# A change to a kernel

A Trainium2 kernel in raw Bass. Each change is traced through the code before it is run; then its result is given, and at the end why.

## The inputs

From the reference program:

~~~python
D_MODEL = 1024
BATCH = 1
SEQ = 1024
DEPTH = 1
D_MIX = D_MODEL
LRU_WIDTH = D_MIX // 2
LRU_BLOCKS = 8
LRU_BLOCK = LRU_WIDTH // LRU_BLOCKS
CONV_WIDTH = 4
LRU_C = 8.0
ATT_HEAD_DIM = 64
ATT_WIDTH = D_MIX - LRU_WIDTH
ATT_HEADS = ATT_WIDTH // (2 * ATT_HEAD_DIM)
ATT_V_DIM = 2 * ATT_HEAD_DIM
Q_BLOCK = 128
ROPE_THETA = 10000.0
D_FF = 4 * D_MODEL
NORM_EPS = 1e-6
IN_COLS = 2 * LRU_WIDTH + 3 * ATT_WIDTH
kernel_name = "hymba_style_rglru_diffattn_layer"
_drawn_inputs = setup_inputs
def setup_inputs(seed: int = 0) -> dict:
    key = jax.random.key(seed)
    ks = jax.random.split(key, 24)
    f32 = jnp.float32
    L = DEPTH
    def nrm(k, shape, scale):
        return jax.random.normal(k, shape, f32) * scale
    def gain(k, n):
        return 1.0 + 0.02 * jax.random.normal(k, (L, n), f32)
    u = jax.random.uniform(ks[10], (L, LRU_WIDTH), f32, 0.9, 0.999)
    a0 = u ** (1.0 / LRU_C)
    lru_lambda = jnp.log(a0) - jnp.log1p(-a0)
    return {
        "x": jax.random.normal(ks[0], (BATCH, SEQ, D_MODEL), f32),
        "norm_mix_pre": gain(ks[1], D_MODEL),
        "w_in": nrm(ks[2], (L, D_MODEL, IN_COLS), D_MODEL ** -0.5),
        "conv_w": nrm(ks[3], (L, CONV_WIDTH, LRU_WIDTH), CONV_WIDTH ** -0.5),
        "conv_b": nrm(ks[4], (L, LRU_WIDTH), 0.01),
        "w_gate_a": nrm(ks[5], (L, LRU_BLOCKS, LRU_BLOCK, LRU_BLOCK), LRU_BLOCK ** -0.5),
        "b_gate_a": nrm(ks[6], (L, LRU_WIDTH), 0.01),
        "w_gate_x": nrm(ks[7], (L, LRU_BLOCKS, LRU_BLOCK, LRU_BLOCK), LRU_BLOCK ** -0.5),
        "b_gate_x": nrm(ks[8], (L, LRU_WIDTH), 0.01),
        "lru_lambda": lru_lambda,
        "lambda_q1": nrm(ks[11], (L, ATT_HEAD_DIM), 0.1),
        "lambda_k1": nrm(ks[12], (L, ATT_HEAD_DIM), 0.1),
        "lambda_q2": nrm(ks[13], (L, ATT_HEAD_DIM), 0.1),
        "lambda_k2": nrm(ks[14], (L, ATT_HEAD_DIM), 0.1),
        "att_head_norm": gain(ks[15], ATT_V_DIM),
        "w_out": nrm(ks[16], (L, D_MIX, D_MODEL), D_MIX ** -0.5),
        "norm_mix_post": gain(ks[17], D_MODEL),
        "norm_mlp_pre": gain(ks[18], D_MODEL),
        "w_up": nrm(ks[19], (L, D_MODEL, D_FF), D_MODEL ** -0.5),
        "w_down": nrm(ks[20], (L, D_FF, D_MODEL), D_FF ** -0.5),
        "norm_mlp_post": gain(ks[21], D_MODEL),
    }
def setup_inputs(seed=0):
    import zlib
    import numpy as np
    out = dict(_drawn_inputs(seed))
    spreads = {}
    factors = {'b_gate_a': 64.0,
     'b_gate_x': 64.0,
     'att_head_norm': 4.179,
     'norm_mix_post': 10.267,
     'norm_mlp_pre': 40.568,
     'norm_mlp_post': 54.55,
     'conv_b': 5.164}
    for name, (base, spread) in spreads.items():
        noise = np.random.default_rng([zlib.crc32(name.encode()), seed]).standard_normal(out[name].shape)
        drawn = base * np.exp(spread * noise) if base else spread * noise
        out[name] = __import__('jax').numpy.asarray(drawn.astype(out[name].dtype))
    for name, factor in factors.items():
        out[name] = (out[name] * factor).astype(out[name].dtype)
    return out
~~~

## The kernel

This version passes the check below. Parts that the changes do not touch are left out, as marked.

~~~python
import math
from contextlib import ExitStack
import numpy as np
import concourse.bass as bass
from concourse import mybir
F32 = mybir.dt.float32
F32R = mybir.dt.float32r
ACT = mybir.ActivationFunctionType
ALU = mybir.AluOpType
AX = mybir.AxisListType
P = 128
D = 1024
T = 1024
KC = D // P
TT = T // P
HALF = 512
LRU = D // 2
LC = LRU // P
HEADS = 4
FF = 4 * D
TAPS = 4
EPS = 1e-6
LAM_INIT = 0.8 - 0.6 * math.exp(-0.3 * 0)
Q_SCALE = 64 ** -0.5
LRU_C = 8.0
GELU_A = 0.044715
GELU_S = 2.0 * math.sqrt(2.0 / math.pi)
MASKED = -1e30
N_LRU = 2 * LC
N_V = 4
N_QK = 2 * HEADS
N_OUT = 16
P_VA = N_LRU
P_VB = P_VA + N_V
P_QK = P_VB + N_V
P_OUT = P_QK + N_QK
P_UP = P_OUT + N_OUT
GROUPS = FF // (2 * P)
PIECES = P_UP + 4 * GROUPS
C_GPRE, C_GMLP = 0, KC
C_CONVW = 2 * KC
C_CONVB = C_CONVW + TAPS * LC
C_BA = C_CONVB + LC
C_BX = C_BA + LC
C_LAM = C_BX + LC
C_HEADG = C_LAM + LC
NCOLS = C_HEADG + 1
def build(nc, x, weights, gate_weights, columns, lam_rows, post_gains, rope, constants, out):
    with ExitStack() as ctx:
        ctx.enter_context(nc.allow_non_contiguous_dma(reason="small parameters"))
        base = (nc.sbuf_base + 63) // 64 * 64
        KB = 1024
        at_x = base
# ... lines 54 to 58 left out
        def sb(name, shape, dt, offset):
            return nc.alloc_sbuf_tensor_at(name, shape, dt, offset=offset)
        xh = sb("xh", [P, KC, T], F32R, at_x)
        xl = sb("xl", [P, KC, T], F32R, at_x + 32 * KB)
        yacc = [sb("yacc0", [P, 4, D], F32, at_x + 16 * KB), sb("yacc1", [P, 4, D], F32, at_x + 48 * KB)]
        x_b = yacc[0]
        hm_b = yacc[1]
        yh = sb("yh", [P, KC, T], F32R, at_y)
        yl = sb("yl", [P, KC, T], F32R, at_y + 32 * KB)
        u_t = sb("u_t", [P, LC, T], F32, at_y)
# ... lines 69 to 72 left out
        x_a = sb("x_a", [P, KC, T], F32, at_y)
        hm_a = sb("hm_a", [P, KC, T], F32, at_y + 32 * KB)
        x_sb = sb("x_sb", [P, TT, D], F32, at_v)
        v_t = sb("v_t", [P, TT, HALF], F32, at_v)
        h_sb = sb("h_sb", [P, TT, D], F32, at_v)
        raw = [sb(f"raw{s}", [P, D], F32, at_w + 4 * s * KB) for s in range(2)]
        wh = [sb(f"wh{s}", [P, D], F32R, at_w + (8 + 4 * s) * KB) for s in range(2)]
        wl = [sb(f"wl{s}", [P, D], F32R, at_w + (16 + 4 * s) * KB) for s in range(2)]
# ... lines 81 to 108 left out
        ident = small("ident", [P, P])
# ... lines 110 to 112 left out
        cols = small("cols", [P, NCOLS])
# ... lines 114 to 116 left out
        mean_sq = small("mean_sq", [P, 5, TT])
        var = small("var", [P, TT])
        root = small("root", [P, TT])
        t1 = small("t1", [P, TT])
        t2 = small("t2", [P, TT])
        rstd = small("rstd", [P, 4, TT])
# ... lines 123 to 136 left out
        pair = [ctx.enter_context(nc.psum_tensor(f"pair{j}", [P, 2 * HALF], F32)) for j in range(4)]
        def bank(b):
            return pair[b // 2][:, HALF * (b % 2):HALF * (b % 2) + HALF]
        def qk(n):
            return (u_t, xc_t)[n // 4][:, n % 4, :]
        def score_bank(s, m):
            b = HALF * (s % 2) if s % TT < 4 else 0
            return pair[m][:, b:]
        def sem(name):
            return ctx.enter_context(nc.semaphore(name))
# ... lines 147 to 150 left out
        raw_loaded = [sem(f"raw_loaded{s}") for s in range(2)]
        w_hi = sem("w_hi")
        w_lo = sem("w_lo")
        piece_used = sem("piece_used")
# ... lines 155 to 168 left out
        tr_done = sem("tr_done")
        tr_hi = sem("tr_hi")
        tr_lo = sem("tr_lo")
# ... lines 172 to 212 left out
        out_bank = sem("out_bank")
        y_copied = sem("y_copied")
        post_var = sem("post_var")
        post_root = sem("post_root")
        x_back = sem("x_back")
        y_scaled = sem("y_scaled")
        h_added = sem("h_added")
        g_post_loaded = sem("g_post_loaded")
        h_done = sem("h_done")
        h_squared = sem("h_squared")
        pre_var = sem("pre_var")
        pre_root = sem("pre_root")
        pre_rstd = sem("pre_rstd")
        hm_scaled = sem("hm_scaled")
        hm_scaled_v = sem("hm_scaled_v")
        acc_zero = sem("acc_zero")
        up_done = sem("up_done")
# ... lines 230 to 246 left out
        def mm3(pe, o, a_hi, a_lo, b_hi, b_lo, first, last):
            pe.matmul(o, a_hi, b_hi, start=first, stop=False)
            pe.matmul(o, a_hi, b_lo, start=False, stop=False)
            return pe.matmul(o, a_lo, b_hi, start=False, stop=last)
        def groups_upto(s):
            return sum(n % TT // 4 + 1 for n in range(s + 1))
        def last_pair(t):
            return (2 + t) % 4
# ... lines 255 to 257 left out
        UNITS = 2 * N_QK
        EARLY = 5
        steps = TT * HEADS
        def unit_bank(u):
            return bank(4 + u % 2 if u <= EARLY else 4)
        def unit_end(u):
            return 2 * (u - EARLY) + 1 if u > EARLY else 1
        MERGED = GROUPS - 2
        def used(p):
            def is_last(n):
                return (P_VA <= n < P_QK or n >= P_OUT) and (n - P_VA) % 4 == 3
            if P_QK <= p < P_OUT:
                return qk_bank, 2 * (p - P_QK) + 2
            quarters = sum(is_last(n) for n in range(p + 1))
            others = N_QK if p >= P_OUT else 0
            return (out_bank, 4 * quarters) if is_last(p) else (piece_used, p + 1 - quarters - others)
        def mixed_slot(k):
            return (k + LC) % KC
        def halves(ap):
            return ap.rearrange("p (a b) -> p a b", b=HALF)
        def tile_a(t_, t):
            return t_[:, 2 * t:2 * t + 2, HALF:T]
        def pieces_of(t):
            return t[:, :].rearrange("p (k c) -> p k c", c=P)
        @block.sync
        def _(sp):
# ... lines 284 to 304 left out
        def _(pool):
# ... lines 306 to 311 left out
            for c in range(LC):
                pool.wait_ge(mix_hi, c + 1)
                nc.gpsimd.tensor_tensor(xl[:, LC + c, :], gel[:, c, :], xh[:, LC + c, :].bitcast(F32),
                                        ALU.subtract).then_inc(lru_mixed, 1)
            pool.wait_ge(spread_done, 2 * HEADS)
            pool.dma_start(g_post[:, :], post_gains[0].partition_broadcast(P)).then_inc(g_post_loaded, 16)
            pool.wait_ge(mix_lo, HEADS)
            for t in range(TT // 2):
                pool.dma_start(tile_a(x_a, t), halves(x[0, P * t:P * t + P, :])).then_inc(x_back, 16)
            for half in range(2):
                if half == 1:
                    pool.wait_ge(out_bank, 3 * TT)
                    pool.dma_start(x_b[:, :, :], x[0, T // 2:T, :].rearrange("(t p) d -> p t d", p=P)
                                   ).then_inc(x_back, 16)
                for t in range(2):
                    pool.wait_ge(y_scaled, 4 * half + t + 1)
                    pool.wait_ge(x_back, 16 * (4 + half))
                    hv = halves(h_sb[:, 4 * half + t, :])
                    xv = halves(x_b[:, t, :]) if half else tile_a(x_a, t)
                    nc.gpsimd.tensor_tensor(hv, hv, xv, ALU.add).then_inc(h_added, 1)
            pool.wait_ge(h_done, 4)
            pool.wait_ge(h_added, 4)
            nc.gpsimd.memset(yacc[0][:, :, :], 0.0).then_inc(acc_zero, 1)
            pool.wait_ge(tr_done, 32)
            nc.gpsimd.memset(yacc[1][:, :, :], 0.0).then_inc(acc_zero, 1)
            for t in range(TT):
                d = slice(0, HALF) if t == TT - 1 else slice(0, D)
                pool.wait_ge(fin_scaled, t + 1)
                nc.gpsimd.tensor_tensor(h_sb[:, t, d], h_sb[:, t, d], yacc[t // 4][:, t % 4, d],
                                        ALU.add).then_inc(fin_done, 1)
        @block.tensor
        def _(pe):
            def transposes(tiles, b):
                for t in range(4):
                    mm = pe.transpose(bank(b)[:, P * t:P * t + P], tiles[t], ident[:, :])
                mm.then_inc(tr_done, 1)
            def feature_bank(slot, o, rh, rl, hf, split_from=None):
                tok = slice(HALF * hf, HALF * hf + HALF)
                for k in range(KC):
                    if split_from is not None:
                        pe.wait_ge(tr_lo, split_from + k + 1)
                    mm = mm3(pe, o, pieces_of(wh[slot])[:, k, :], pieces_of(wl[slot])[:, k, :],
                             rh[:, k, tok], rl[:, k, tok], k == 0, k == KC - 1)
                return mm
            def feature_piece(slot, out_pair, rh, rl):
                for hf in range(2):
                    yield feature_bank(slot, out_pair[:, HALF * hf:HALF * hf + HALF], rh, rl, hf)
            def token_piece(slot, j, tiles, bank0, copied=None, chunk=lambda k: k):
                for kk in range(2):
                    k = 2 * j + kk
                    w_cols = slice(HALF * kk, HALF * kk + HALF)
                    for n, t in enumerate(tiles):
                        tok = slice(P * t, P * t + P)
                        if k == 0 and copied is not None:
                            pe.wait_ge(copied[0], copied[1] + n + 1)
                        mm = mm3(pe, bank(bank0 + n), xh[:, chunk(k), tok], xl[:, chunk(k), tok], wh[slot][:, w_cols],
                                 wl[slot][:, w_cols], k == 0, k == KC - 1)
                        if k == KC - 1:
                            mm.then_inc(out_bank, 1)
                if j < KC // 2 - 1:
                    mm.then_inc(piece_used, 1)
# ... lines 373 to 505 left out
            def spread(h):
                pe.wait_ge(diag_done, h + 1)
                if h >= 2:
                    pe.wait_ge(o_norm, h - 1)
                for hf in range(2):
                    mm = pe.matmul(pair[2 + h % 2][:, HALF * hf:HALF * hf + HALF], ones[:, :],
                                   diag[:, h % 2, HALF * hf:HALF * hf + HALF], start=True, stop=True)
                    mm.then_inc(spread_done, 1)
            def hm_transposes(half, k):
                if half == 0:
                    tiles = [hm_a[:, 2 * t + k // 4, HALF + P * (k % 4):HALF + P * (k % 4) + P] for t in range(4)]
                else:
                    tiles = [hm_b[:, t, P * k:P * k + P] for t in range(4)]
                if k < 4:
                    pe.wait_ge(y_copied, 12 + 4 * half)
                else:
                    pe.wait_ge(tr_lo, 16 + 8 * half + k - 3)
                transposes(tiles, 4 * half + k % 4)
            for quarter in range(4):
                for j in range(4):
                    pe.wait_ge(w_lo, P_OUT + 4 * quarter + j + 1)
                    if quarter == 0:
                        if j < 2:
# ... lines 529 to 534 left out
                        if j == 2:
                            spread(2)
                            spread(3)
                    if quarter == 3 and j >= 2:
                        pe.wait_ge(hm_scaled, 4)
                        for k in range(4 * (j - 2), 4 * (j - 2) + 4):
                            hm_transposes(0, k)
                    token_piece(j % 2, j, range(4 * (quarter // 2), 4 * (quarter // 2) + 4), 4 * (quarter % 2),
                                (y_copied, 4 * quarter - 8) if quarter >= 2 else None, mixed_slot)
            def up(g2):
                for cc in range(2):
                    pe.wait_ge(w_lo, 2 * g2 + (P_UP - 2) + cc + 1)
                    for mm in feature_piece(cc, pair[cc], yh, yl):
                        mm.then_inc(up_done, 1)
            def up_waits(g2):
                pe.wait_ge(relu_done, 2 * g2)
            def down(g, par, wait_piece):
                pe.wait_ge(act_lo, 4 * g + 4)
                pe.wait_ge(w_lo, wait_piece)
                for t in range(TT):
                    if t >= 2 or not (isinstance(g, int) and g == 0):
                        pe.wait_ge(y_added, 8 * g + t - 1)
                    tok = slice(P * t, P * t + P)
                    for hf in range(2):
                        o = pair[2 + t % 2][:, HALF * hf:HALF * hf + HALF]
                        d = slice(HALF * hf, HALF * hf + HALF)
                        for cc in range(2):
                            a = 2 * par + cc
                            mm = mm3(pe, o, xh[:, a, tok], xl[:, a, tok], wdh[:, cc, d], wdl[:, cc, d], cc == 0,
                                     cc == 1)
                    mm.then_inc(down_done, 1)
# ... lines 566 to 596 left out
            for cc in range(2):
                pe.wait_ge(w_lo, P_UP + cc + 1)
                feature_bank(cc, bank(2 * cc), yh, yl, 0, 16).then_inc(up_done, 1)
            pe.wait_ge(hm_scaled, 6)
            pe.wait_ge(hm_scaled_v, 2)
            for k in range(KC):
                hm_transposes(1, k)
            for cc in range(2):
                feature_bank(cc, bank(2 * cc + 1), yh, yl, 1, 24).then_inc(up_done, 1)
            up_waits(2)
            up(2)
            down(0, 0, P_UP + 6)
# ... lines 609 to 622 left out
        def _(act):
            def hi(p, dst, slot_wait=None):
                s = slot_wait[2]
                act.wait_ge(raw_loaded[s], slot_wait[3])
                if slot_wait[0] is not None:
                    act.wait_ge(slot_wait[0], slot_wait[1])
                act.activation(dst, raw[s][:, :], ACT.Copy).then_inc(w_hi, 1)
            def hi_early(p):
                free = (None, None) if p < 2 else used(p - 2)
                hi(p, wh[p % 2][:, :], (*free, p % 2, 16 * (p // 2 + 1)))
# ... lines 633 to 649 left out
            def split_hi(n, dst, gain0, b):
                hf, k = divmod(n % 16, KC)
                act.wait_ge(tr_done, n + 1)
                act.activation(dst[:, k, HALF * hf:HALF * hf + HALF], bank(b), ACT.Copy,
                               scale=cols[:, gain0 + k:gain0 + k + 1]).then_inc(tr_hi, 1)
# ... lines 655 to 709 left out
            def v_copies(half):
                for t in range(4 * half, 4 * half + 4):
                    act.wait_ge(out_bank, t + 1)
                    act.activation(v_t[:, t, :], bank(t), ACT.Copy).then_inc(v_ready, 1)
# ... lines 714 to 787 left out
            for h in range(HEADS):
                if h % 2 == 0:
                    hi_early(P_OUT + 2 + h // 2)
                act.wait_ge(o_norm, h + 1)
                act.activation(xh[:, h, :], qk(2 * h), ACT.Copy).then_inc(mix_hi, 1)
            def roots(half, var_sem, root_sem):
                sl = slice(4 * half, 4 * half + 4)
                act.wait_ge(var_sem, half + 1)
                act.activation(root[:, sl], var[:, sl], ACT.Sqrt).then_inc(root_sem, 1)
            def copies(quarter):
                cols_ = slice(HALF * (quarter % 2), HALF * (quarter % 2) + HALF)
                for n in range(4):
                    t = 4 * (quarter // 2) + n
                    o = bank(4 * (quarter % 2) + n)
                    done = 4 * quarter + n
                    act.wait_ge(out_bank, TT + done + 1)
                    act.activation(h_sb[:, t, cols_], o, ACT.Copy)
                    if done >= 2:
                        act.wait_ge(y_copied, done - 1)
                    act.activation(junk[:, done % 2, 0:HALF], o, ACT.Square,
                                   accum_out=mean_sq[:, 4 if quarter % 2 else 1, t:t + 1]).then_inc(y_copied, 1)
            def h_squares(half, tiles):
                for t in tiles:
                    n = 4 * half + t
                    if t < 2:
                        act.wait_ge(h_added, 2 * half + t + 1)
                    else:
                        act.wait_ge(h_done, 2 * half + t - 1)
                    if n >= 2:
                        act.wait_ge(h_squared, n - 1)
                    act.wait_ge(y_copied, 8 * half + 8)
                    act.activation(junk[:, n % 2, :], h_sb[:, n, :], ACT.Square,
                                   accum_out=mean_sq[:, 2, n:n + 1]).then_inc(h_squared, 1)
            def hm_tiles(half):
                act.wait_ge(pre_rstd, half + 1)
                for t in range(2 if half else 4):
                    act.activation(halves(hm_b[:, t, :]) if half else tile_a(hm_a, t),
                                   halves(h_sb[:, 4 * half + t, :]), ACT.Copy,
                                   scale=rstd[:, 2, 4 * half + t:4 * half + t + 1]).then_inc(hm_scaled, 1)
            for quarter in range(2):
                p = P_OUT + 4 * quarter
                for j in range(4 if quarter == 0 else 2, 6):
                    hi_early(p + j)
# ... lines 831 to 833 left out
            roots(0, post_var, post_root)
            hi_early(p + 3)
            h_squares(0, (0, 1))
            hi_early(p + 4)
            h_squares(0, (2, 3))
            roots(0, pre_var, pre_root)
            hm_tiles(0)
            hi_early(p + 5)
            copies(2)
            p = P_OUT + 12
            hi_early(p + 2)
            for k in range(4):
                split_hi(16 + k, yh, C_GMLP, k)
            hi_early(p + 3)
            for k in range(4, KC):
                split_hi(16 + k, yh, C_GMLP, k % 4)
            hi_early(p + 4)
            copies(3)
            roots(1, post_var, post_root)
            hi_early(p + 5)
            h_squares(1, range(4))
            roots(1, pre_var, pre_root)
            hm_tiles(1)
            for k in range(KC):
                split_hi(24 + k, yh, C_GMLP, 4 + k % 4)
            def act_unit(g, par, cc, hf):
                first = isinstance(g, int) and g == 0
                n, slot = (2 * hf + cc, cc) if first else (4 * g + 2 * cc + hf, hf)
                act.wait_ge(up_done, n + 1)
                if not (first and hf == 0):
                    act.wait_ge(act_lo, n - 1)
                act.activation(relu[:, slot, :], bank(2 * cc + hf), ACT.Relu).then_inc(relu_done, 1)
                act.wait_ge(relu_done, n + 1)
                act.activation(xh[:, 2 * par + cc, HALF * hf:HALF * hf + HALF], relu[:, slot, :],
                               ACT.Square).then_inc(act_hi, 1)
# ... lines 869 to 875 left out
                    late = 2 if up_next else 0
                    w = (None, None) if isinstance(g, int) and g == 0 else (down_done, 8 * g)
                    hi(None, wdh[:, cc, :], (*w, cc, 32 * g + 16 * (P_UP // 2 + 2 + late // 2)))
            for hf in range(2):
                for cc in range(2):
                    act_unit(0, 0, cc, hf)
            act.wait_ge(h_squared, TT)
            for cc in range(2):
                hi(None, wh[cc][:, :], (up_done, 3 + cc, cc, 16 * (P_UP // 2 + 2)))
# ... lines 885 to 912 left out
        def _(dve):
            chain = [0]
            def link(ins):
                chain[0] += 1
                ins.then_inc(dve_chain, 1)
                dve.wait_ge(dve_chain, chain[0])
            def lo(dst, src_hi, s, n):
                dve.wait_ge(w_hi, n)
                dve.tensor_tensor(dst, raw[s][:, :], src_hi.bitcast(F32), ALU.subtract).then_inc(w_lo, 1)
            def lo_early(p):
                lo(wl[p % 2][:, :], wh[p % 2][:, :], p % 2, p + 1)
            def rsqrt_pre(sums, v, n, signal):
                dve.tensor_scalar(v, sums, 1.0 / n, EPS, ALU.mult, ALU.add).then_inc(signal, 1)
            def rsqrt_post(v, r, a, b, result, signal=None):
                link(dve.reciprocal(a, r))
                link(dve.tensor_tensor(b, v, a, ALU.mult))
                link(dve.scalar_tensor_tensor(b, b, -0.5, a, ALU.mult, ALU.mult))
                ins = dve.scalar_tensor_tensor(result, b, 1.5, a, ALU.add, ALU.mult)
                ins.then_inc(signal, 1) if signal else link(ins)
# ... lines 932 to 947 left out
            def split_lo(n, dst_h, dst_l, gain0, b):
                hf, k = divmod(n % 16, KC)
                cols_ = slice(HALF * hf, HALF * hf + HALF)
                dve.wait_ge(tr_hi, n + 1)
                dve.scalar_tensor_tensor(dst_l[:, k, cols_], bank(b), cols[:, gain0 + k:gain0 + k + 1],
                                         dst_h[:, k, cols_].bitcast(F32), ALU.mult,
                                         ALU.subtract).then_inc(tr_lo, 1)
# ... lines 955 to 1035 left out
            def rope_cos(n):
                dve.wait_ge(rope_loaded, 16)
                dve.wait_ge(q_copied, 2 * n + 2)
                dve.wait_ge(rot_loaded, 64 * (n + 1))
                dve.tensor_tensor(q_sb[:, n % 2, :], q_sb[:, n % 2, :], cos_t[:, 0, :], ALU.mult).then_inc(rope_step, 1)
            def rope_sin(n):
                dve.tensor_tensor(q_rot[:, :], q_rot[:, :], cos_t[:, 1, :], ALU.mult).then_inc(rope_step, 1)
                dve.wait_ge(rope_step, 2 * n + 2)
                dve.tensor_tensor(qk(n), q_sb[:, n % 2, :], q_rot[:, :], ALU.add).then_inc(qk_ready, 1)
# ... lines 1045 to 1056 left out
            def max_step(s):
                for m in range(2):
                    dve.wait_ge(scores, 2 * s + m + 1)
                    dve.tensor_reduce(negmax[:, s % 2, m:m + 1], score_bank(s, m)[:, 0:P * (s % TT + 1)], AX.X, ALU.max,
                                      negate=True).then_inc(maxed, 1)
# ... lines 1062 to 1089 left out
            for h in range(0, HEADS, 2):
# ... lines 1091 to 1097 left out
                for n in range(h, h + 2):
                    dve.wait_ge(o_norm, n + 1)
                    dve.wait_ge(mix_hi, LC + n + 1)
                    dve.tensor_tensor(xl[:, n, :], qk(2 * n), xh[:, n, :].bitcast(F32),
                                      ALU.subtract).then_inc(mix_lo, 1)
            def post_mean(half):
                sl = slice(4 * half, 4 * half + 4)
                dve.wait_ge(y_copied, 8 * half + 8)
                link(dve.tensor_tensor(mean_sq[:, 1, sl], mean_sq[:, 1, sl], mean_sq[:, 4, sl], ALU.add))
                rsqrt_pre(mean_sq[:, 1, sl], var[:, sl], D, post_var)
            def post_norm(half):
                sl = slice(4 * half, 4 * half + 4)
                dve.wait_ge(post_root, half + 1)
                rsqrt_post(var[:, sl], root[:, sl], t1[:, sl], t2[:, sl], rstd[:, 1, sl])
            def y_scale(half, tiles):
                for n in tiles:
                    t = 4 * half + n
                    dve.scalar_tensor_tensor(h_sb[:, t, :], h_sb[:, t, :], rstd[:, 1, t:t + 1], g_post[:, :],
                                             ALU.mult, ALU.mult).then_inc(y_scaled, 1)
            def x_add(half):
                dve.wait_ge(x_back, 16 * (4 + half))
                for n in range(2, 4):
                    t = 4 * half + n
                    dve.wait_ge(y_scaled, t + 1)
                    hv = halves(h_sb[:, t, :])
                    xv = halves(x_b[:, n, :]) if half else tile_a(x_a, n)
                    dve.tensor_tensor(hv, hv, xv, ALU.add).then_inc(h_done, 1)
            def pre_norm(half):
                sl = slice(4 * half, 4 * half + 4)
                dve.wait_ge(h_squared, 4 * half + 4)
                rsqrt_pre(mean_sq[:, 2, sl], var[:, sl], D, pre_var)
                dve.wait_ge(pre_root, half + 1)
                rsqrt_post(var[:, sl], root[:, sl], t1[:, sl], t2[:, sl], rstd[:, 2, sl], pre_rstd)
                if half == 1:
                    dve.wait_ge(pre_rstd, 2)
                    for t in range(2, 4):
                        dve.tensor_scalar(hm_b[:, t, :], h_sb[:, 4 + t, :], rstd[:, 2, 4 + t:5 + t], None,
                                          ALU.mult).then_inc(hm_scaled_v, 1)
            for quarter in range(2):
                for j in range(4 if quarter == 0 else 2, 6):
                    lo_early(P_OUT + 4 * quarter + j)
            dve.wait_ge(g_post_loaded, 16)
            p = P_OUT + 8
            post_mean(0)
            lo_early(p + 2)
            post_norm(0)
            y_scale(0, (0, 1))
            lo_early(p + 3)
            y_scale(0, (2, 3))
            x_add(0)
            lo_early(p + 4)
            pre_norm(0)
            lo_early(p + 5)
            p = P_OUT + 12
            lo_early(p + 2)
            for k in range(4):
                split_lo(16 + k, yh, yl, C_GMLP, k)
            lo_early(p + 3)
            for k in range(4, KC):
                split_lo(16 + k, yh, yl, C_GMLP, k % 4)
            lo_early(p + 4)
            post_mean(1)
            post_norm(1)
            y_scale(1, range(4))
            x_add(1)
            lo_early(p + 5)
            pre_norm(1)
            for k in range(KC):
                split_lo(24 + k, yh, yl, C_GMLP, 4 + k % 4)
            def act_unit(g, par, cc, hf):
                first = isinstance(g, int) and g == 0
                n, slot = (2 * hf + cc, cc) if first else (4 * g + 2 * cc + hf, hf)
                dve.wait_ge(act_hi, n + 1)
                dve.tensor_tensor(relu[:, slot, :], relu[:, slot, :], relu[:, slot, :],
                                  ALU.mult).then_inc(relu_sq, 1)
                dve.wait_ge(relu_sq, n + 1)
                tok = slice(HALF * hf, HALF * hf + HALF)
                dve.tensor_tensor(xl[:, 2 * par + cc, tok], relu[:, slot, :], xh[:, 2 * par + cc, tok].bitcast(F32),
                                  ALU.subtract).then_inc(act_lo, 1)
            def sums(g):
                for t in range(TT):
                    dve.wait_ge(down_done, 8 * g + t + 1)
                    y = yacc[t // 4][:, t % 4, :]
                    dve.tensor_tensor(y, y, pair[2 + t % 2][:, :], ALU.add).then_inc(y_added, 1)
            def act_group(g, par, up_next):
                for cc in range(2):
                    act_unit(g, par, cc, 0)
                    act_unit(g, par, cc, 1)
                    if up_next:
                        lo(wl[cc][:, :], wh[cc][:, :], cc, 4 * g + P_UP + 2 + cc + 1)
            def down_lo(g, up_next):
                for cc in range(2):
                    lo(wdl[:, cc, :], wdh[:, cc, :], cc, 4 * g + P_UP + (4 if up_next else 2) + cc + 1)
            for hf in range(2):
                for cc in range(2):
                    act_unit(0, 0, cc, hf)
            for cc in range(2):
                lo(wl[cc][:, :], wh[cc][:, :], cc, P_UP + 2 + cc + 1)
            down_lo(0, True)
            dve.wait_ge(acc_zero, 2)
            with dve.Fori(0, (GROUPS - 4) // 2) as i:
                for par in range(2):
# ... lines 1200 to 1239 left out
def row_pieces(w, n_cols):
    r = D // n_cols
    w = w.reshape(-1, r, P, w.shape[1] // n_cols, n_cols)
    return w.transpose(3, 0, 2, 1, 4).reshape(-1, P, D)
def column_pieces(w):
    return w.reshape(KC, P, -1, P).transpose(2, 1, 0, 3).reshape(-1, P, D)
# ... lines 1246 to 1259 left out
def lay_out_gates(wa, wx):
    g = np.zeros((P, LC, 2, P), np.float32)
    for n, w in enumerate((wa, wx)):
        for c in range(LC):
            for b in range(2):
                g[64 * b:64 * b + 64, c, n, 64 * b:64 * b + 64] = w[2 * c + b]
    return g
def lay_out_columns(i):
    def col(v):
        return np.asarray(v).reshape(-1, P).T
# ... lines 1270 to 1274 left out
def rope_tables():
    half = np.float32(32)
    freqs = np.float32(10000.0) ** (-np.arange(32, dtype=np.float32) / half)
    ang = np.arange(T, dtype=np.float32)[:, None] * freqs[None, :]
    cos, sin = np.cos(ang).T, np.sin(ang).T
    return np.stack([np.concatenate([cos] * 4), np.concatenate([-sin, sin] * 2)], 1).astype(np.float32)
def kernel(**inputs):
# ... lines 1282 to 1297 left out
    args = [nc.dram_tensor(n, a.shape, mybir.dt.from_np(a.dtype), kind="ExternalInput").ap()
            for n, a in arrays.items()]
    out = nc.dram_tensor("out", (1, T, D), F32, kind="ExternalOutput").ap()
# ... lines 1301 to 1303 left out
~~~

## The check

Each version is built for the chip and then run in the instruction-level simulator with its race detector on. The run must end, and the outputs must be finite and agree with the reference within bounds. A version can fail by a data race, a semaphore race, a deadlock, NaN or inf, wrong values, a read of memory that it has not written, or a refusal by the build. The simulator fills memory that was never written with NaN and refuses most reads of bytes that still belong to an earlier tile.

## Change 1, to the kernel above

~~~diff
--- before.py
+++ after.py
@@ -61,8 +61,7 @@
         xh = sb("xh", [P, KC, T], F32R, at_x)
         xl = sb("xl", [P, KC, T], F32R, at_x + 32 * KB)
         yacc = [sb("yacc0", [P, 4, D], F32, at_x + 16 * KB), sb("yacc1", [P, 4, D], F32, at_x + 48 * KB)]
-        x_b = yacc[0]
-        hm_b = yacc[1]
+        x_b = sb("x_b", [P, KC, T], F32, at_x)
         yh = sb("yh", [P, KC, T], F32R, at_y)
         yl = sb("yl", [P, KC, T], F32R, at_y + 32 * KB)
         u_t = sb("u_t", [P, LC, T], F32, at_y)
@@ -266,6 +265,8 @@
         def used(p):
             def is_last(n):
                 return (P_VA <= n < P_QK or n >= P_OUT) and (n - P_VA) % 4 == 3
+            if p >= P_UP - 2:
+                return piece_used, 2 * LC + 2 * N_V - 2 + 9 + p - (P_UP - 2) + 1
             if P_QK <= p < P_OUT:
                 return qk_bank, 2 * (p - P_QK) + 2
             quarters = sum(is_last(n) for n in range(p + 1))
@@ -277,6 +278,13 @@
             return ap.rearrange("p (a b) -> p a b", b=HALF)
         def tile_a(t_, t):
             return t_[:, 2 * t:2 * t + 2, HALF:T]
+        def tile_b(n):
+            return x_b[:, 2 * n:2 * n + 2, 0:HALF]
+        def late_out(j):
+            if j < 2:
+                return xl[:, 4 * j:4 * j + 2, 0:HALF], xl[:, 4 * j + 2:4 * j + 4, 0:HALF]
+            return halves(wh[j - 2][:, :]), halves(wl[j - 2][:, :])
+        late = [(0, 1), (2,), (3,)]
         def pieces_of(t):
             return t[:, :].rearrange("p (k c) -> p k c", c=P)
         @block.sync
@@ -318,22 +326,18 @@
             pool.wait_ge(mix_lo, HEADS)
             for t in range(TT // 2):
                 pool.dma_start(tile_a(x_a, t), halves(x[0, P * t:P * t + P, :])).then_inc(x_back, 16)
+            pool.wait_ge(out_bank, 2 * TT)
+            for n in range(TT // 2):
+                t = TT // 2 + n
+                pool.dma_start(tile_b(n), halves(x[0, P * t:P * t + P, :])).then_inc(x_back, 16)
+            for t in range(2):
+                pool.wait_ge(y_scaled, t + 1)
+                pool.wait_ge(x_back, 16 * 4)
+                hv = halves(h_sb[:, t, :])
+                nc.gpsimd.tensor_tensor(hv, hv, tile_a(x_a, t), ALU.add).then_inc(h_added, 1)
+            pool.wait_ge(tr_done, 32)
             for half in range(2):
-                if half == 1:
-                    pool.wait_ge(out_bank, 3 * TT)
-                    pool.dma_start(x_b[:, :, :], x[0, T // 2:T, :].rearrange("(t p) d -> p t d", p=P)
-                                   ).then_inc(x_back, 16)
-                for t in range(2):
-                    pool.wait_ge(y_scaled, 4 * half + t + 1)
-                    pool.wait_ge(x_back, 16 * (4 + half))
-                    hv = halves(h_sb[:, 4 * half + t, :])
-                    xv = halves(x_b[:, t, :]) if half else tile_a(x_a, t)
-                    nc.gpsimd.tensor_tensor(hv, hv, xv, ALU.add).then_inc(h_added, 1)
-            pool.wait_ge(h_done, 4)
-            pool.wait_ge(h_added, 4)
-            nc.gpsimd.memset(yacc[0][:, :, :], 0.0).then_inc(acc_zero, 1)
-            pool.wait_ge(tr_done, 32)
-            nc.gpsimd.memset(yacc[1][:, :, :], 0.0).then_inc(acc_zero, 1)
+                nc.gpsimd.memset(yacc[half][:, :, :], 0.0).then_inc(acc_zero, 1)
             for t in range(TT):
                 d = slice(0, HALF) if t == TT - 1 else slice(0, D)
                 pool.wait_ge(fin_scaled, t + 1)
@@ -511,17 +515,46 @@
                     mm = pe.matmul(pair[2 + h % 2][:, HALF * hf:HALF * hf + HALF], ones[:, :],
                                    diag[:, h % 2, HALF * hf:HALF * hf + HALF], start=True, stop=True)
                     mm.then_inc(spread_done, 1)
-            def hm_transposes(half, k):
-                if half == 0:
-                    tiles = [hm_a[:, 2 * t + k // 4, HALF + P * (k % 4):HALF + P * (k % 4) + P] for t in range(4)]
-                else:
-                    tiles = [hm_b[:, t, P * k:P * k + P] for t in range(4)]
-                if k < 4:
-                    pe.wait_ge(y_copied, 12 + 4 * half)
-                else:
-                    pe.wait_ge(tr_lo, 16 + 8 * half + k - 3)
-                transposes(tiles, 4 * half + k % 4)
-            for quarter in range(4):
+            def first_half_transposes():
+                pe.wait_ge(hm_scaled, 4)
+                for k in range(KC):
+                    if k == 0:
+                        pe.wait_ge(y_copied, 12)
+                    elif k >= 4:
+                        pe.wait_ge(tr_lo, 16 + k - 3)
+                    transposes([hm_a[:, 2 * t + k // 4, HALF + P * (k % 4):HALF + P * (k % 4) + P] for t in range(4)],
+                               k % 4)
+            def late_transposes(n0):
+                for b in range(4):
+                    if n0 == 0 and b == 0:
+                        pe.wait_ge(y_copied, 16)
+                        pe.wait_ge(hm_scaled, 6)
+                    elif n0 == 2:
+                        pe.wait_ge(hm_scaled_v, 2)
+                        pe.wait_ge(tr_lo, 24 + 2 * b + 2)
+                    for k in (2 * b, 2 * b + 1):
+                        for n in (n0, n0 + 1):
+                            at = 2 * P * (k % 2) + P * (n - n0)
+                            mm = pe.transpose(bank(4 + b)[:, at:at + P],
+                                              tile_b(n)[:, k // 4, P * (k % 4):P * (k % 4) + P], ident[:, :])
+                    mm.then_inc(tr_done, 1)
+            def late_tiles(tiles, order):
+                for j in order:
+                    w_h, w_l = late_out(j)
+                    pe.wait_ge(w_lo, P_UP - 4 + j + 1)
+                    for n in tiles:
+                        tok = slice(P * (4 + n), P * (4 + n) + P)
+                        if j == order[0]:
+                            pe.wait_ge(y_copied, 4 + n + 1)
+                        for kk in range(2):
+                            k = mixed_slot(2 * j + kk)
+                            mm = mm3(pe, bank(4 + n), xh[:, k, tok], xl[:, k, tok], w_h[:, kk, :], w_l[:, kk, :],
+                                     j == order[0] and kk == 0, j == order[-1] and kk == 1)
+                        if j == order[-1]:
+                            mm.then_inc(out_bank, 1)
+                    if tiles == late[-1] and j >= 2:
+                        mm.then_inc(piece_used, 1)
+            for quarter in range(3):
                 for j in range(4):
                     pe.wait_ge(w_lo, P_OUT + 4 * quarter + j + 1)
                     if quarter == 0:
@@ -535,12 +568,12 @@
                         if j == 2:
                             spread(2)
                             spread(3)
-                    if quarter == 3 and j >= 2:
-                        pe.wait_ge(hm_scaled, 4)
-                        for k in range(4 * (j - 2), 4 * (j - 2) + 4):
-                            hm_transposes(0, k)
                     token_piece(j % 2, j, range(4 * (quarter // 2), 4 * (quarter // 2) + 4), 4 * (quarter % 2),
-                                (y_copied, 4 * quarter - 8) if quarter >= 2 else None, mixed_slot)
+                                (y_copied, 0) if quarter == 2 else None, mixed_slot)
+            late_tiles(late[0], (0, 1, 2, 3))
+            first_half_transposes()
+            late_tiles(late[1], (2, 3, 0, 1))
+            late_tiles(late[2], (2, 3, 0, 1))
             def up(g2):
                 for cc in range(2):
                     pe.wait_ge(w_lo, 2 * g2 + (P_UP - 2) + cc + 1)
@@ -597,12 +630,9 @@
             for cc in range(2):
                 pe.wait_ge(w_lo, P_UP + cc + 1)
                 feature_bank(cc, bank(2 * cc), yh, yl, 0, 16).then_inc(up_done, 1)
-            pe.wait_ge(hm_scaled, 6)
-            pe.wait_ge(hm_scaled_v, 2)
-            for k in range(KC):
-                hm_transposes(1, k)
+                late_transposes(2 * cc)
             for cc in range(2):
-                feature_bank(cc, bank(2 * cc + 1), yh, yl, 1, 24).then_inc(up_done, 1)
+                feature_bank(cc, bank(2 * cc + 1), yh, yl, 1, 32).then_inc(up_done, 1)
             up_waits(2)
             up(2)
             down(0, 0, P_UP + 6)
@@ -794,9 +824,13 @@
                 sl = slice(4 * half, 4 * half + 4)
                 act.wait_ge(var_sem, half + 1)
                 act.activation(root[:, sl], var[:, sl], ACT.Sqrt).then_inc(root_sem, 1)
-            def copies(quarter):
+            def late_root(n, var_sem, root_sem):
+                sl = slice(4 + late[n][0], 4 + late[n][-1] + 1)
+                act.wait_ge(var_sem, n + 2)
+                act.activation(root[:, sl], var[:, sl], ACT.Sqrt).then_inc(root_sem, 1)
+            def copies(quarter, tiles=range(4)):
                 cols_ = slice(HALF * (quarter % 2), HALF * (quarter % 2) + HALF)
-                for n in range(4):
+                for n in tiles:
                     t = 4 * (quarter // 2) + n
                     o = bank(4 * (quarter % 2) + n)
                     done = 4 * quarter + n
@@ -809,10 +843,10 @@
             def h_squares(half, tiles):
                 for t in tiles:
                     n = 4 * half + t
-                    if t < 2:
-                        act.wait_ge(h_added, 2 * half + t + 1)
+                    if n < 2:
+                        act.wait_ge(h_added, n + 1)
                     else:
-                        act.wait_ge(h_done, 2 * half + t - 1)
+                        act.wait_ge(h_done, n - 1)
                     if n >= 2:
                         act.wait_ge(h_squared, n - 1)
                     act.wait_ge(y_copied, 8 * half + 8)
@@ -821,9 +855,23 @@
             def hm_tiles(half):
                 act.wait_ge(pre_rstd, half + 1)
                 for t in range(2 if half else 4):
-                    act.activation(halves(hm_b[:, t, :]) if half else tile_a(hm_a, t),
+                    act.activation(tile_b(t) if half else tile_a(hm_a, t),
                                    halves(h_sb[:, 4 * half + t, :]), ACT.Copy,
                                    scale=rstd[:, 2, 4 * half + t:4 * half + t + 1]).then_inc(hm_scaled, 1)
+            def late_hi(j):
+                p = P_UP - 4 + j
+                if j < 2:
+                    act.wait_ge(out_bank, 2 * TT)
+                else:
+                    act.wait_ge(*used(p - 4))
+                act.wait_ge(raw_loaded[p % 2], 16 * (p // 2 + 1))
+                act.activation(late_out(j)[0], halves(raw[p % 2][:, :]), ACT.Copy).then_inc(w_hi, 1)
+            def late_highs(n0):
+                for k in range(KC):
+                    act.wait_ge(tr_done, 24 + 2 * n0 + k // 2 + 1)
+                    act.activation(yh[:, k, HALF + P * n0:HALF + P * n0 + 2 * P],
+                                   bank(4 + k // 2)[:, 2 * P * (k % 2):2 * P * (k % 2) + 2 * P], ACT.Copy,
+                                   scale=cols[:, C_GMLP + k:C_GMLP + k + 1]).then_inc(tr_hi, 1)
             for quarter in range(2):
                 p = P_OUT + 4 * quarter
                 for j in range(4 if quarter == 0 else 2, 6):
@@ -834,28 +882,33 @@
             roots(0, post_var, post_root)
             hi_early(p + 3)
             h_squares(0, (0, 1))
-            hi_early(p + 4)
+            late_hi(0)
+            late_hi(1)
             h_squares(0, (2, 3))
             roots(0, pre_var, pre_root)
             hm_tiles(0)
-            hi_early(p + 5)
+            late_hi(2)
             copies(2)
-            p = P_OUT + 12
-            hi_early(p + 2)
+            late_hi(3)
+            copies(3, (0, 1))
             for k in range(4):
                 split_hi(16 + k, yh, C_GMLP, k)
-            hi_early(p + 3)
+            late_root(0, post_var, post_root)
             for k in range(4, KC):
                 split_hi(16 + k, yh, C_GMLP, k % 4)
-            hi_early(p + 4)
-            copies(3)
-            roots(1, post_var, post_root)
-            hi_early(p + 5)
-            h_squares(1, range(4))
-            roots(1, pre_var, pre_root)
+            h_squares(1, (0, 1))
+            copies(3, (2,))
+            late_root(1, post_var, post_root)
+            late_root(0, pre_var, pre_root)
             hm_tiles(1)
-            for k in range(KC):
-                split_hi(24 + k, yh, C_GMLP, 4 + k % 4)
+            hi_early(P_UP)
+            hi_early(P_UP + 1)
+            h_squares(1, (2,))
+            copies(3, (3,))
+            late_root(1, pre_var, pre_root)
+            late_root(2, post_var, post_root)
+            h_squares(1, (3,))
+            late_root(2, pre_var, pre_root)
             def act_unit(g, par, cc, hf):
                 first = isinstance(g, int) and g == 0
                 n, slot = (2 * hf + cc, cc) if first else (4 * g + 2 * cc + hf, hf)
@@ -876,9 +929,12 @@
                     late = 2 if up_next else 0
                     w = (None, None) if isinstance(g, int) and g == 0 else (down_done, 8 * g)
                     hi(None, wdh[:, cc, :], (*w, cc, 32 * g + 16 * (P_UP // 2 + 2 + late // 2)))
-            for hf in range(2):
-                for cc in range(2):
-                    act_unit(0, 0, cc, hf)
+            for cc in range(2):
+                act.wait_ge(tr_done, 28)
+                act_unit(0, 0, cc, 0)
+                late_highs(2 * cc)
+            for cc in range(2):
+                act_unit(0, 0, cc, 1)
             act.wait_ge(h_squared, TT)
             for cc in range(2):
                 hi(None, wh[cc][:, :], (up_done, 3 + cc, cc, 16 * (P_UP // 2 + 2)))
@@ -1100,70 +1156,97 @@
                     dve.wait_ge(mix_hi, LC + n + 1)
                     dve.tensor_tensor(xl[:, n, :], qk(2 * n), xh[:, n, :].bitcast(F32),
                                       ALU.subtract).then_inc(mix_lo, 1)
-            def post_mean(half):
-                sl = slice(4 * half, 4 * half + 4)
-                dve.wait_ge(y_copied, 8 * half + 8)
+            def post_mean(sl, last):
+                dve.wait_ge(y_copied, last)
                 link(dve.tensor_tensor(mean_sq[:, 1, sl], mean_sq[:, 1, sl], mean_sq[:, 4, sl], ALU.add))
                 rsqrt_pre(mean_sq[:, 1, sl], var[:, sl], D, post_var)
-            def post_norm(half):
-                sl = slice(4 * half, 4 * half + 4)
-                dve.wait_ge(post_root, half + 1)
+            def post_norm(sl, n):
+                dve.wait_ge(post_root, n + 1)
                 rsqrt_post(var[:, sl], root[:, sl], t1[:, sl], t2[:, sl], rstd[:, 1, sl])
-            def y_scale(half, tiles):
-                for n in tiles:
-                    t = 4 * half + n
+            def y_scale(tiles):
+                for t in tiles:
                     dve.scalar_tensor_tensor(h_sb[:, t, :], h_sb[:, t, :], rstd[:, 1, t:t + 1], g_post[:, :],
                                              ALU.mult, ALU.mult).then_inc(y_scaled, 1)
-            def x_add(half):
-                dve.wait_ge(x_back, 16 * (4 + half))
-                for n in range(2, 4):
-                    t = 4 * half + n
+            def pre_mean(sl, last):
+                dve.wait_ge(h_squared, last)
+                rsqrt_pre(mean_sq[:, 2, sl], var[:, sl], D, pre_var)
+            def pre_norm(sl, n):
+                dve.wait_ge(pre_root, n + 1)
+                rsqrt_post(var[:, sl], root[:, sl], t1[:, sl], t2[:, sl], rstd[:, 2, sl], pre_rstd)
+            def late_slice(n):
+                return slice(4 + late[n][0], 4 + late[n][-1] + 1)
+            def late_mean(n):
+                post_mean(late_slice(n), 12 + late[n][-1] + 1)
+            def late_sum(n):
+                post_norm(late_slice(n), n + 1)
+                for m in late[n]:
+                    t = 4 + m
+                    y_scale((t,))
+                    dve.wait_ge(x_back, 16 * 8)
                     dve.wait_ge(y_scaled, t + 1)
                     hv = halves(h_sb[:, t, :])
-                    xv = halves(x_b[:, n, :]) if half else tile_a(x_a, n)
-                    dve.tensor_tensor(hv, hv, xv, ALU.add).then_inc(h_done, 1)
-            def pre_norm(half):
-                sl = slice(4 * half, 4 * half + 4)
-                dve.wait_ge(h_squared, 4 * half + 4)
-                rsqrt_pre(mean_sq[:, 2, sl], var[:, sl], D, pre_var)
-                dve.wait_ge(pre_root, half + 1)
-                rsqrt_post(var[:, sl], root[:, sl], t1[:, sl], t2[:, sl], rstd[:, 2, sl], pre_rstd)
-                if half == 1:
-                    dve.wait_ge(pre_rstd, 2)
-                    for t in range(2, 4):
-                        dve.tensor_scalar(hm_b[:, t, :], h_sb[:, 4 + t, :], rstd[:, 2, 4 + t:5 + t], None,
-                                          ALU.mult).then_inc(hm_scaled_v, 1)
+                    dve.tensor_tensor(hv, hv, tile_b(m), ALU.add).then_inc(h_done, 1)
+            def late_scale(n):
+                dve.wait_ge(pre_rstd, n + 2)
+                for m in late[n]:
+                    t = 4 + m
+                    dve.tensor_scalar(tile_b(m), halves(h_sb[:, t, :]), rstd[:, 2, t:t + 1], None,
+                                      ALU.mult).then_inc(hm_scaled_v, 1)
+            def late_lo(j):
+                p = P_UP - 4 + j
+                w_h, w_l = late_out(j)
+                dve.wait_ge(w_hi, p + 1)
+                dve.tensor_tensor(w_l, halves(raw[p % 2][:, :]), w_h.bitcast(F32), ALU.subtract).then_inc(w_lo, 1)
+            def late_lows(n0):
+                for k in range(KC):
+                    c = slice(HALF + P * n0, HALF + P * n0 + 2 * P)
+                    dve.wait_ge(tr_hi, 24 + 4 * n0 + k + 1)
+                    dve.scalar_tensor_tensor(yl[:, k, c], bank(4 + k // 2)[:, 2 * P * (k % 2):2 * P * (k % 2) + 2 * P],
+                                             cols[:, C_GMLP + k:C_GMLP + k + 1], yh[:, k, c].bitcast(F32),
+                                             ALU.mult, ALU.subtract).then_inc(tr_lo, 1)
             for quarter in range(2):
                 for j in range(4 if quarter == 0 else 2, 6):
                     lo_early(P_OUT + 4 * quarter + j)
             dve.wait_ge(g_post_loaded, 16)
             p = P_OUT + 8
-            post_mean(0)
+            first = slice(0, 4)
+            post_mean(first, 8)
             lo_early(p + 2)
-            post_norm(0)
-            y_scale(0, (0, 1))
+            post_norm(first, 0)
+            y_scale((0, 1))
             lo_early(p + 3)
-            y_scale(0, (2, 3))
-            x_add(0)
-            lo_early(p + 4)
-            pre_norm(0)
-            lo_early(p + 5)
-            p = P_OUT + 12
-            lo_early(p + 2)
+            y_scale((2, 3))
+            late_lo(0)
+            late_lo(1)
+            dve.wait_ge(x_back, 16 * 4)
+            for t in range(2, 4):
+                dve.wait_ge(y_scaled, t + 1)
+                hv = halves(h_sb[:, t, :])
+                dve.tensor_tensor(hv, hv, tile_a(x_a, t), ALU.add).then_inc(h_done, 1)
+            pre_mean(first, 4)
+            pre_norm(first, 0)
+            late_lo(2)
+            late_lo(3)
             for k in range(4):
                 split_lo(16 + k, yh, yl, C_GMLP, k)
-            lo_early(p + 3)
+            late_mean(0)
             for k in range(4, KC):
                 split_lo(16 + k, yh, yl, C_GMLP, k % 4)
-            lo_early(p + 4)
-            post_mean(1)
-            post_norm(1)
-            y_scale(1, range(4))
-            x_add(1)
-            lo_early(p + 5)
-            pre_norm(1)
-            for k in range(KC):
-                split_lo(24 + k, yh, yl, C_GMLP, 4 + k % 4)
+            late_sum(0)
+            late_mean(1)
+            pre_mean(late_slice(0), 6)
+            late_sum(1)
+            pre_norm(late_slice(0), 1)
+            lo_early(P_UP)
+            lo_early(P_UP + 1)
+            late_mean(2)
+            pre_mean(late_slice(1), 7)
+            late_sum(2)
+            pre_norm(late_slice(1), 2)
+            late_scale(1)
+            pre_mean(late_slice(2), 8)
+            pre_norm(late_slice(2), 3)
+            late_scale(2)
             def act_unit(g, par, cc, hf):
                 first = isinstance(g, int) and g == 0
                 n, slot = (2 * hf + cc, cc) if first else (4 * g + 2 * cc + hf, hf)
@@ -1188,9 +1271,11 @@
             def down_lo(g, up_next):
                 for cc in range(2):
                     lo(wdl[:, cc, :], wdh[:, cc, :], cc, 4 * g + P_UP + (4 if up_next else 2) + cc + 1)
-            for hf in range(2):
-                for cc in range(2):
-                    act_unit(0, 0, cc, hf)
+            for cc in range(2):
+                act_unit(0, 0, cc, 0)
+                late_lows(2 * cc)
+            for cc in range(2):
+                act_unit(0, 0, cc, 1)
             for cc in range(2):
                 lo(wl[cc][:, :], wh[cc][:, :], cc, P_UP + 2 + cc + 1)
             down_lo(0, True)
~~~

### Trace

1. Hunks in order.
 - `x_b` becomes a [P, KC, T] F32 view at `at_x` (over `xh`); `hm_b` goes.
 - `used(p)` gains a `piece_used` branch for p >= P_UP - 2.
 - New `tile_b`, `late_out` and `late` = (0,1), (2,), (3,).
 - Pool: four x DMAs into `tile_b` after `out_bank` 16; both memsets after `tr_done` 32; `h_added` now totals 2.
 - PE: quarter 3 becomes `late_tiles` (banks 4..7); `first_half_transposes` uses banks 0..3, `late_transposes` banks 4..7.
 - PE tail: `late_transposes(2 * cc)` sits between up banks; `split_from` changes from 24 to 32.
 - ACT: `late_root`, `copies(quarter, tiles)`, new `h_squares` indices, `late_hi`, `late_highs`, a new order.
 - DVE: norms per slice, `late_sum`, `late_scale`, `late_lo`, `late_lows`, a new order.

2. Overlay of `x_b`. `tile_b(n)` is chunks 2n and 2n+1, tokens 0..511 of `xh`. Quarters 0 and 1 read tokens 0..511, quarters 2 and 3 read tokens 512..1023. `out_bank` is 8 after V and 16 after quarter 1, so `pool.wait_ge(out_bank, 2 * TT)` releases exactly the half that is overwritten. `late_out(0)` and `late_out(1)` take tokens 0..511 of `xl` under the same count: `act.wait_ge(out_bank, 2 * TT)`. The low halves follow through `w_hi`. These overlays close.

3. Counts of `used`. LC = 4, N_V = 4, so the new branch gives 8+8-2+9+0+1 = 24 for P_UP-2 and 25 for P_UP-1. PE raises `piece_used` 8 (LRU) + 6 (V) + 9 (quarters 0..2) = 23, then two more from `if tiles == late[-1] and j >= 2`. For `late_hi(2)`, p-4 = 34: four finished quarters, eight others, 35-4-8 = 23, which is quarter 2's j = 2, the last reader of `wh[0]`. For `late_hi(3)`, p-4 = 35 is a last piece: `out_bank` 20. Both agree.

4. `late_tiles`. Banks 4 and 5 accumulate over j = 0..3; bank 6 and then bank 7 over (2,3,0,1), each with one start at `order[0]`, kk = 0 and one stop at `order[-1]`, kk = 1. The groups lie in separate banks, so a start clears no other group's bits. `pe.wait_ge(y_copied, 4 + n + 1)` is quarter 1's copy of that bank. This closes.

5. `x_back`. Pool issues four x_a DMAs, waits `out_bank` 16, and issues four more DMAs on the same semaphore; only then comes `pool.wait_ge(x_back, 16 * 4)`. DVE also waits for 64. Must the 64 come from the first four? No wait on `x_back` stands between the two batches, and `out_bank` does not depend on x_a. The Trainium skill's page on DMA says that two DMAs in flight sharing a semaphore can fill each other's count, and that one queue does not order completions. The old code had Pool wait for 64 before issuing its fifth DMA. A wait that different increments can meet is therefore possible here. It needs the first batch to be still in flight, or a detector that ignores timing. It stays open as a possible fault.

6. Tail of PE against ACT and DVE. `tr_done` is 16 at the start of the MLP, 24 after the first half, 28 and 32 after the late calls. ACT's `act.wait_ge(tr_done, 28)` holds back the write of `xh` chunk 0, tokens 0..511, until `tile_b(0)` has been transposed. `late_highs(0)` waits 25..28 and `late_highs(2)` waits 29..32. `late_lows` waits `tr_hi` 25..32 and 33..40. `late_transposes(2)` reuses bank 4+b after `tr_lo` 24+2b+2, when both of the bank's chunks have been split. The second up banks wait `tr_lo` 33..40. These values agree, provided ACT gets there.

7. ACT in its new order, counting `y_copied`. Its only printed increment is one per tile in `copies`. Quarters 0 and 1 give 8, which `post_mean(first, 8)` needs. `copies(2)` gives 12, matching `pe.wait_ge(y_copied, 12)`. `copies(3, (0, 1))` has done = 12 and 13, giving 14, matching `late_mean(0)`: 12 + 1 + 1 = 14.
 Next on ACT come four `split_hi`, `late_root(0, post_var, post_root)`, four `split_hi`, and `h_squares(1, (0, 1))`.

8. `h_squares(1, (0, 1))`, first trip: half = 1, t = 0, n = 4. The changed lines wait `h_done` n-1 = 3: DVE gives 2 for tiles 2 and 3, and `late_sum(0)` gives the third. `h_squared` 3 is already met by the first half. Then comes the unchanged line `act.wait_ge(y_copied, 8 * half + 8)`, which is 16.
 Can `y_copied` be 16 here? It is 14. The 15th increment comes from `copies(3, (2,))` and the 16th from `copies(3, (3,))`, both later in ACT's own program. In the old order `copies(3)` ran whole before `h_squares(1, range(4))`, so 16 had already been signalled.
 Could the lines left out supply the two increments? If they raised `y_copied` earlier, the exact counts 8, 12 and 14 above would release their waiters early. Nothing printed suggests it, and the count starts with quarter 0's copies.

9. What the stop does to the others. `h_squared` stays at 4. DVE passes `late_sum(0)`, but `late_mean(1)` waits `y_copied` 15, which never comes. PE can finish `late_tiles(late[2], ...)`, since the `y_copied` waits of the last two calls are only 7 and 8 and their `w_lo` counts are given by `late_lo`, and then waits `w_lo` P_UP+1, which DVE gives only after `late_mean(1)`. Pool waits `tr_done` 32. No engine can raise `y_copied` except ACT, so the stop is permanent. Each ACT instruction would have to pass its own queue's waiting one, and the skill's page on PSUM gives ScalarE's queue as strict FIFO.

10. Remaining places. `hm_scaled` reaches 6 with `hm_tiles(1)` and `hm_scaled_v` 2 with `late_scale(1)` and `late_scale(2)`. `late_root` waits 2, 3, 4 against as many increments of `post_var` and `pre_var`. The new DVE operands are SBUF views or one PSUM operand, and Pool's are all in SBUF. Nothing further appears. The sync loads (lines 284 to 304) are left out and not judged.

11. Weighing. The `x_back` wait of step 5 is met earlier but is only possible, and depends on whether one queue's DMAs are held to be ordered. The `y_copied` wait of step 8 is certain on every schedule: ACT waits for 16 with 14 signalled, and the other two increments lie behind it in its own stream. The forecast is a hang, with a semaphore race on `x_back` as the second possibility.

Verdict before the run: it deadlocks (chance of passing: 3 in 100).

### Result

The version failed with a semaphore race.

~~~text
SemaphoreRace: Pool (I-207) waits for semaphore $174 x_back >= 64, which can be met by Pool (I-196) (incremented it to 16), Pool (I-197) (incremented it to 32), Pool (I-198) (incremented it to 48), Pool (I-199) (incremented it to 64) and also by Pool (I-201) (incremented it to 80), Pool (I-202) (incremented it to 96), Pool (I-203) (incremented it to 112), Pool (I-204) (incremented it to 128): on hardware the wait may pass after either.
~~~

## Trying a fix

Step 5: I-207 is Pool's `x_back` 64 wait; I-196 to I-199 are the `x_a` DMAs, I-201 to I-204 the `tile_b` ones. The wait belongs between the batches. Step 8's `y_copied` 16 also needs mending; shortening it requires `h_squared` 5 before tile 6 reuses `junk`.

~~~diff
--- before.py
+++ after.py
@@ -327,4 +327,5 @@
             for t in range(TT // 2):
                 pool.dma_start(tile_a(x_a, t), halves(x[0, P * t:P * t + P, :])).then_inc(x_back, 16)
+            pool.wait_ge(x_back, 16 * 4)
             pool.wait_ge(out_bank, 2 * TT)
             for n in range(TT // 2):
@@ -333,5 +334,4 @@
             for t in range(2):
                 pool.wait_ge(y_scaled, t + 1)
-                pool.wait_ge(x_back, 16 * 4)
                 hv = halves(h_sb[:, t, :])
                 nc.gpsimd.tensor_tensor(hv, hv, tile_a(x_a, t), ALU.add).then_inc(h_added, 1)
@@ -839,4 +839,6 @@
                     if done >= 2:
                         act.wait_ge(y_copied, done - 1)
+                    if done >= 14:
+                        act.wait_ge(h_squared, done - 9)
                     act.activation(junk[:, done % 2, 0:HALF], o, ACT.Square,
                                    accum_out=mean_sq[:, 4 if quarter % 2 else 1, t:t + 1]).then_inc(y_copied, 1)
@@ -850,5 +852,5 @@
                     if n >= 2:
                         act.wait_ge(h_squared, n - 1)
-                    act.wait_ge(y_copied, 8 * half + 8)
+                    act.wait_ge(y_copied, 12 + max(2, t + 1) if half else 8)
                     act.activation(junk[:, n % 2, :], h_sb[:, n, :], ACT.Square,
                                    accum_out=mean_sq[:, 2, n:n + 1]).then_inc(h_squared, 1)
~~~

The second batch is issued only after 64, so its increments follow those that Pool and DVE count. `h_squares` now waits 14, 14, 15 and 16, each signalled earlier on ACT. The waits for `h_squared` 5 and 6 follow the squares that raise them and keep the two `junk` slots ordered. The main risk is another fault in the reordered tail, or in the left-out sync loads, that the race hid; the printed counts otherwise agree. Chance of passing: 77 in 100.

The patched version failed with a data race.

~~~text
PsumBankConflict: PSUM bank conflict (core 0): DVE READ(pair2) and the earlier Activation READ(pair2) both use PSUM bank 4, partitions 0-31, and nothing orders them: the earlier instruction is Activation instruction #395 and engine DVE is only synchronized with Activation instructions through #394. Two engines may not access one 2048-byte PSUM bank within the same 32-partition quadrant at the same time, reads included and whether or not their bytes overlap (here partitions 0-127 on Activation and 0-127 on DVE): the bank is one single-ported RAM per partition and the hardware does not arbitrate. On trn2 the NEFF runs to completion and NRT reports TRAINIUM_NC_ERROR_TYPE_PSUM_COLLISION (NRT_EXEC_COMPLETED_WITH_ERR, code 1004), a colliding read can return corrupted data and a colliding Activation or DVE write is mostly dropped; measured for every pairing of a PE write, an Activation read or write and a DVE read or write in one block, clean across quadrants and across banks. Order the two with a semaphore wait, or put them on different banks. (neuron-cc's scheduler fences such pairs, in a
~~~

### A second try, on top of the first

The first fault is gone, and the run got past `h_squares`; a fault hidden behind them now shows. `late_transposes` packs chunks 2b and 2b+1 into `bank(4 + b)`. In `late_lows`, DVE waits for `tr_hi` 24 + 4 * n0 + k + 1, so an even k is released by ACT's read of that chunk alone. ACT's next instruction in `late_highs` reads the odd chunk from the same bank. The message fits this: DVE is synchronized through Activation #394, while #395 also reads bank 4. The same holds for banks 5 to 7 and for both calls. DVE must wait until ACT has read both chunks. Rounding the count up to the pair in `late_lows` does so for all four banks; PE's reuse already waits for both low halves.

~~~diff
--- before.py
+++ after.py
@@ -1203,5 +1203,5 @@
                 for k in range(KC):
                     c = slice(HALF + P * n0, HALF + P * n0 + 2 * P)
-                    dve.wait_ge(tr_hi, 24 + 4 * n0 + k + 1)
+                    dve.wait_ge(tr_hi, 24 + 4 * n0 + 2 * (k // 2) + 2)
                     dve.scalar_tensor_tensor(yl[:, k, c], bank(4 + k // 2)[:, 2 * P * (k % 2):2 * P * (k % 2) + 2 * P],
                                              cols[:, C_GMLP + k:C_GMLP + k + 1], yh[:, k, c].bitcast(F32),
~~~

DVE now waits for `tr_hi` 26, 26, 28, 28 and so on to 32, then 34 to 40 in the second call. ACT raises each pair without waiting for DVE in between, so no new cycle arises. ACT returns to a bank only after `tr_done`, which PE raises after `tr_lo` has counted both chunks. Other printed bank uses hold one reader at a time. A further fault after this point, or in left-out lines, remains possible. Chance of passing: 85 in 100.

The patched version passed the check.

The run confirms the patch as a whole; no run tested the `h_squared` wait alone, nor was the patched version run on a chip. It cures the reported faults. The two x batches no longer overlap, and for each even chunk DVE no longer overlaps ACT's read of the odd one. Only tile 6 needs the `junk` wait. "The printed counts otherwise agree" was false: `late_lows` waited one short for even k.

## Why change 1 failed

A wait for a count is safe when any increment it does not count is ordered after the wait or after the counted increments; a semaphore race is a failure in itself. Before the change, Pool passed a wait for 64 before issuing its fifth DMA on `x_back`; the change issues the four `tile_b` DMAs before that wait.

A chip could be harmed: the Trainium skill's DMA page reports stale data when two DMAs in flight share one semaphore. Pool's add could then read `x_a` bytes not yet landed. The `out_bank` wait may put time between the batches, but does not order their completions.

The second message states its rule: two engines may not access one bank and quadrant at once, even for two reads. Before the change, each `split_hi` chunk filled a bank with one ACT read, so `split_lo`'s wait for `tr_hi` n + 1 covered it.

The trace in hindsight. Step 5 found the cause, batches and wait included, but left it "a possible fault". Step 11 then ranked the `y_copied` stop first because it is "certain on every schedule". Step 5 left open whether the detector needs the first batch still in flight. Step 11 made the race depend on whether one queue's DMAs are held to be ordered, though step 5 had already said that one queue does not order completions. Pool reaches its wait once `y_scaled` is 1, in the first half, before ACT reaches `h_squares(1, (0, 1))`, so the race is met first.

Step 8's arithmetic holds: 14 signalled, 16 wanted. The patched version waits for 14, 15 and 16 in the three calls; the hang itself was not run.

Step 10's "Nothing further appears" passed over `late_lows`, which the second run reported; step 6 had checked only that the totals agree, not which reads of a bank they cover. Step 10 also passed over `junk`: `copies(3, (2,))` writes `junk[:, 0, 0:HALF]`, which `h_squares(1, (0, 1))` writes for n = 4, with no wait on that write's count between them. The patched version waits for `h_squared` 5 there; no run reported this place.

To carry over. When a change moves a second batch of DMAs ahead of the wait for the first on a shared semaphore, check whether the later increments can fill that wait, and count this as a failure in itself; where another failure is forecast too, ask which of the two waits must be reached first. When it packs two chunks into one PSUM bank that two engines access, check that a wait for one chunk also covers the other engine's access to the other chunk.
